# A change to a kernel

A Trainium2 kernel in raw Bass. Each change is traced through the code before it is run; then its result is given, and at the end why.

## The inputs

From the reference program:

~~~python
D_MODEL = 1024
BATCH = 1
SEQ = 256
DEPTH = 2
HEAD_DIM = 64
CHUNK = 64
Q_BLOCK = 128
N_HEADS_A = 8
N_HEADS_B = 8
N_HEADS_C = 8
N_HEADS_D = 8
N_KV_D = 2
LEFT_CHUNKS_C = 8
REL_CLIP = 128
WINDOW_D = 128
WINDOW_CHUNKS_D = WINDOW_D // CHUNK
D_FF = 2816
D_PLE = 256
EPS = 1e-6
NEG = -1e30
A_W = N_HEADS_A * HEAD_DIM
B_W = N_HEADS_B * HEAD_DIM
C_W = N_HEADS_C * HEAD_DIM
D_W = N_HEADS_D * HEAD_DIM
KV_W = N_KV_D * HEAD_DIM
MIX_EVEN = A_W + B_W
MIX_ODD = C_W + D_W
IN_EVEN = 3 * A_W + N_HEADS_A + 3 * B_W
IN_ODD = 3 * C_W + D_W + 2 * KV_W
kernel_name = 'hybrid_streaming_fox_sb_chunk_swa'
_drawn_inputs = setup_inputs
def setup_inputs(seed: int = 0) -> dict:
    key = jax.random.key(seed)
    ks = jax.random.split(key, 24)
    f32 = jnp.float32
    ne = (DEPTH + 1) // 2
    no = DEPTH // 2
    def w(k, shape, fan_in):
        return jax.random.normal(k, shape, f32) * fan_in ** -0.5
    def gain(k, shape):
        return 1.0 + 0.01 * jax.random.normal(k, shape, f32)
    return {
        'x': jax.random.normal(ks[0], (BATCH, SEQ, D_MODEL), f32),
        'p': jax.random.normal(ks[1], (DEPTH, BATCH, SEQ, D_PLE), f32),
        'ln_ffn1': gain(ks[2], (DEPTH, D_MODEL)),
        'w_ffn1_gu': w(ks[3], (DEPTH, D_MODEL, 2 * D_FF), D_MODEL),
        'w_ffn1_down': w(ks[4], (DEPTH, D_FF, D_MODEL), D_FF),
        'ln_mix': gain(ks[5], (DEPTH, D_MODEL)),
        'w_in_even': w(ks[6], (ne, D_MODEL, IN_EVEN), D_MODEL),
        'b_forget': 1.0 + 5.0 * jax.random.uniform(ks[7], (ne, N_HEADS_A), f32),
        'w_out_even': w(ks[8], (ne, MIX_EVEN, D_MODEL), MIX_EVEN),
        'w_in_odd': w(ks[9], (no, D_MODEL, IN_ODD), D_MODEL),
        'rel_bias': 0.1 * jax.random.normal(ks[10], (no, N_HEADS_C, 2 * REL_CLIP + 1), f32),
        'sinks': 0.5 * jax.random.normal(ks[11], (no, N_HEADS_D), f32),
        'w_out_odd': w(ks[12], (no, MIX_ODD, D_MODEL), MIX_ODD),
        'ln_ffn2': gain(ks[13], (DEPTH, D_MODEL)),
        'w_ffn2_gu': w(ks[14], (DEPTH, D_MODEL, 2 * D_FF), D_MODEL),
        'w_ffn2_down': w(ks[15], (DEPTH, D_FF, D_MODEL), D_FF),
        'ln_ple': gain(ks[16], (DEPTH, D_MODEL)),
        'w_ple_gate': w(ks[17], (DEPTH, D_MODEL, D_MODEL), D_MODEL),
        'w_ple_proj': w(ks[18], (DEPTH, D_PLE, D_MODEL), D_PLE),
        'ln_final': gain(ks[19], (D_MODEL,)),
    }
def setup_inputs(seed=0):
    import zlib
    import numpy as np
    out = dict(_drawn_inputs(seed))
    spreads = {}
    factors = {'ln_ffn1': 8.0,
     'ln_mix': 8.0,
     'rel_bias': 31.774,
     'sinks': 7.806,
     'ln_ffn2': 8.0,
     'ln_ple': 64.0,
     'ln_final': 32.215}
    for name, (base, spread) in spreads.items():
        noise = np.random.default_rng([zlib.crc32(name.encode()), seed]).standard_normal(out[name].shape)
        drawn = base * np.exp(spread * noise) if base else spread * noise
        out[name] = __import__('jax').numpy.asarray(drawn.astype(out[name].dtype))
    for name, factor in factors.items():
        out[name] = (out[name] * factor).astype(out[name].dtype)
    return out
~~~

## The kernel

This version passes the check below. Parts that the changes do not touch are left out, as marked.

~~~python
from contextlib import ExitStack
import concourse.bass as bass
from concourse import mybir
ALU = mybir.AluOpType
ACT = mybir.ActivationFunctionType
AX_X = mybir.AxisListType.X
F32 = mybir.dt.float32
F32R = mybir.dt.float32r
BF16 = mybir.dt.bfloat16
I32 = mybir.dt.int32
P = 128
D_MODEL, SEQ, D_FF, D_PLE, DEPTH = 1024, 256, 2816, 256, 2
HD = 64
HEADS = 8
GROUP_W = HEADS * HD
CHUNK = 64
REL_CLIP = 128
KD = D_MODEL // P
KF = D_FF // P
KPLE = D_PLE // P
TOK = SEQ // P
EPS = 1e-6
BIG = 1e30
RING = 4
CH = KD * 256
CH_DOWN = (KF // 2) * P
LOGITS = 3 * P
MAGIC = 0x5F3759DF
NO_SIGN = 0x7FFFFFFF
SCALE = HD ** -0.5
class Phase:
    def __init__(self, kind, layer, which, c0, chunks, units):
        self.kind, self.layer, self.which, self.c0, self.chunks = kind, layer, which, c0, chunks
        self.unit = units
def plan():
    phases, c = [], 0
    for layer in range(DEPTH):
        for kind, which, chunks, unit in (
            ("gu", 0, 2 * KF // 2, CH // 2), ("down", 0, 2 * KD, CH_DOWN // 2),
            ("in", 0, 12 if layer == 0 else 9, CH // 2), ("out", 0, 4, CH // 2),
            ("gu", 1, 2 * KF // 2, CH // 2), ("down", 1, 2 * KD, CH_DOWN // 2),
            ("proj", 0, 1, CH // 2), ("gate", 0, 4, CH // 2),
        ):
            phases.append(Phase(kind, layer, which, c, chunks, unit))
            c += chunks
    return phases, c
# ... lines 47 to 71 left out
PLE_TILES = [("p", m) for m in range(KD)] + [("g", m) for m in range(KD)]
def ple_bank(kind, m):
    return m % 4 if kind == "g" else (m + 4) % 6
def chunk_ends(phases):
    ends, T = [], KD
    for ph in phases:
# ... lines 78 to 96 left out
def trunk(nc, x, p, ln_ffn1, w_ffn1_gu, w_ffn1_down, ln_mix, w_in_even, b_forget, w_out_even, w_in_odd,
# ... lines 98 to 101 left out
    for ph in phases:
# ... lines 103 to 108 left out
    rel_scratch = nc.dram_tensor("rel_scratch", [HEADS, 3 * P], F32)
    with ExitStack() as ctx:
        def sb(name, shape, dt):
            return ctx.enter_context(nc.sbuf_tensor(name, shape, dt))
        def sem(name):
            return ctx.enter_context(nc.semaphore(name))
# ... lines 115 to 118 left out
        with ExitStack() as region:
            osp = region.enter_context(nc.sbuf_tensor("osp", [P, KD, 2, SEQ], F32R))
            qT = region.enter_context(nc.sbuf_tensor("qT", [P, 8, SEQ], F32))
            kT = region.enter_context(nc.sbuf_tensor("kT", [P, 8, SEQ], F32))
            vN = region.enter_context(nc.sbuf_tensor("vN", [P, TOK, 2 * GROUP_W], F32))
        with ExitStack() as region:
            hankel = region.enter_context(nc.sbuf_tensor("hankel", [P, HEADS, 257], F32))
        with ExitStack() as region:
            xin = region.enter_context(nc.sbuf_tensor("xin", [P, TOK, D_MODEL], F32))
            gin = region.enter_context(nc.sbuf_tensor("gin", [P, P], F32))
            proj = region.enter_context(nc.sbuf_tensor("proj", [P, KD, SEQ], F32))
            yT = region.enter_context(nc.sbuf_tensor("yT", [P, KD, SEQ], F32))
            yN = region.enter_context(nc.sbuf_tensor("yN", [P, TOK, D_MODEL], F32))
            rel_sb = region.enter_context(nc.sbuf_tensor("rel_sb", [HEADS, 3 * P], F32))
        hff = sb("hff", [P, KF, 2, SEQ], F32R)
        with ExitStack() as region:
            xsB = region.enter_context(nc.sbuf_tensor("xsB", [P, KD, 2, SEQ], F32R))
        with ExitStack() as region:
            pin = region.enter_context(nc.sbuf_tensor("pin", [P, TOK, D_PLE], F32))
            region.enter_context(nc.sbuf_tensor("pin_pad", [P, 6 * 2 * SEQ - TOK * D_PLE], F32))
            psp = region.enter_context(nc.sbuf_tensor("psp", [P, KPLE, 2, SEQ], F32R))
        bias = sb("bias", [P, HEADS, LOGITS], F32)
        probs = sb("probs", [P, 2, LOGITS], F32)
        probsT = sb("probsT", [P, 2, LOGITS], F32)
        bias_swa = sb("bias_swa", [P, 2, LOGITS], F32)
        mask_causal = sb("mask_causal", [P, LOGITS], F32)
        mask_chunk = sb("mask_chunk", [P, LOGITS], F32)
        dist_swa = sb("dist_swa", [P, LOGITS], F32)
        mask_sb = sb("mask_sb", [P, P], BF16)
        identb = sb("identb", [P, P], BF16)
        ident = sb("ident", [P, P], F32)
        cumtri = sb("cumtri", [P, 2 * P], F32)
        negtri = sb("negtri", [P, P], F32)
        negones = sb("negones", [P, P], F32)
        gains = sb("gains", [P, (4 * DEPTH + 1) * KD], F32)
        gate_n = sb("gate_n", [P, 2, SEQ], F32)
        silu = sb("silu", [P, SEQ], F32)
        hidden = sb("hidden", [P, SEQ], F32)
        tile_s = sb("tile_s", [P, SEQ], F32)
        sq = sb("sq", [P, 2, SEQ], F32)
        sqsum = sb("sqsum", [P, SEQ], F32)
        rstd = sb("rstd", [P, SEQ], F32)
        rdiag = sb("rdiag", [P, TOK, P], F32)
        var = sb("var", [P, 2], F32)
        nhalf = sb("nhalf", [P, 2], F32)
        rcol = sb("rcol", [P, 2], F32)
        rtmp = sb("rtmp", [P, 2], F32)
        wf_raw = sb("wf_raw", [P, KD, HEADS], F32)
        wf = sb("wf", [P, 2, KD, HEADS], F32R)
        bf = sb("bf", [P, HEADS], F32)
        nsink = sb("nsink", [P, HEADS], F32)
        fl = sb("fl", [P, TOK, HEADS], F32)
        fa = sb("fa", [P, TOK, HEADS], F32)
        logf = sb("logf", [P, TOK, HEADS], F32)
        fcum = sb("fcum", [P, TOK, HEADS], F32)
        negmax = sb("negmax", [P, 2, 2], F32)
        rowsum = sb("rowsum", [P, 4, 2], F32)
        sinkexp = sb("sinkexp", [P, 4, 2], F32)
        rinv = sb("rinv", [P, 4, 2], F32)
        ps = ctx.enter_context(nc.psum_tensor("ps", [P, 8, 512], F32))
        BANK_S, BANK_PT, BANK_F = 4, 6, 7
        BANK_O = (3, 7)
        BANK_COL, BANK_ROW = 7, 6
        landed = [sem(f"landed{s}") for s in range(RING)]
        hi = sem("hi")
        lo = sem("lo")
        tile_done = sem("tile_done")
        in_x, in_g, in_p, in_small = sem("in_x"), sem("in_g"), sem("in_p"), sem("in_small")
        in_rel, rel_out, rel_back, rel_ext = sem("in_rel"), sem("rel_out"), sem("rel_back"), sem("rel_ext")
        consts = sem("consts")
        dist_abs, dist_done = sem("dist_abs"), sem("dist_done")
        gains_t, gains_ready = sem("gains_t"), sem("gains_ready")
        gu_norm = sem("gu_norm")
        gu_silu, gu_prod, gu_hi, gu_lo = sem("gu_silu"), sem("gu_prod"), sem("gu_hi"), sem("gu_lo")
        resid, xs_hi, xs_lo = sem("resid"), sem("xs_hi"), sem("xs_lo")
        sq_ready, sq_added = sem("sq_ready"), sem("sq_added")
        col_done, row_done = sem("col_done"), sem("row_done")
        nstep, rcol_ready, rdiag_ready, rstd_ready = sem("nstep"), sem("rcol_ready"), sem("rdiag_ready"), sem("rstd_ready")
        qk_ready, v_ready = sem("qk_ready"), sem("v_ready")
        f_biased = sem("f_biased")
        wf_hi, wf_lo, fl_done, f_step, f_act = sem("wf_hi"), sem("wf_lo"), sem("fl_done"), sem("f_step"), sem("f_act")
        half_resid, tile_half = sem("half_resid"), sem("tile_half")
        fcum_done, fk_done, bias_ready = sem("fcum_done"), sem("fk_done"), sem("bias_ready")
        chunk_bias = sem("chunk_bias")
        swa_bias = sem("swa_bias")
        k_swapped = sem("k_swapped")
        scores_done, logits_ready = sem("scores_done"), sem("logits_ready")
        exp_done, pt_done, pt_ready = sem("exp_done"), sem("pt_done"), sem("pt_ready")
# ... lines 207 to 209 left out
        p_t, p_hi, p_lo = sem("p_t"), sem("p_hi"), sem("p_lo")
        proj_ready, g_norm, g_sig, g_prod = sem("proj_ready"), sem("g_norm"), sem("g_sig"), sem("g_prod")
        y_ready, y_turned, y_low, y_high, stored = sem("y_ready"), sem("y_turned"), sem("y_low"), sem("y_high"), sem("stored")
        N_CONSTS, N_IDENT = 21, 2
        GU_START = 2
        def gu_bank(f):
            return 4 * (f // 2 % 2) + f % 2
        def gain(norm, m):
            col = (norm % 4) * DEPTH * KD + (norm // 4) * KD + m if norm < 4 * DEPTH else 4 * DEPTH * KD + m
            return gains[:, col:col + 1]
        def stream(norm):
            return xsB if norm == 4 else xsA
# ... lines 222 to 225 left out
        def head_q(g):
            _, group, h = heads[g]
            r = HD * (h % 2)
            return slice(r, r + HD), 4 * group + h // 2
        def head_k(g):
            layer, group, h = heads[g]
            if layer == 1 and group == 1:
                return 4 if h // 4 == h % 2 else 5
            return 4 * group + h // 2
        def head_v(g):
            layer, group, h = heads[g]
            return GROUP_W * group + HD * (h // 4 if layer == 1 and group == 1 else h)
        IN_TILES = [in_tiles(layer) for layer in range(DEPTH)]
        FIRST_SLOT = (12, 8)
        SLOTS = 2 * HEADS + 3
        PLE_UNITS = {"p": (0, 1, 0, 1, 0, 1, 0, 0), "g": (1, 1, 1, 1, 1, 1, 1, 0)}
        def in_units(ph, n):
            tiles = IN_TILES[ph.layer]
            ends = n + 1 == len(tiles) or tiles[n + 1][0] > tiles[n][0]
            return 2 * (ph.c0 + tiles[n][0] + RING) + ends
        def in_bank(n):
            return n % 4 if n < 8 else (n - 8) % 3
        def slots(layer, n):
            return (n - FIRST_SLOT[layer],) if n >= FIRST_SLOT[layer] else ()
        def out_slots(layer, m):
            i = len(IN_TILES[layer]) - FIRST_SLOT[layer] + m
            return (i,) if i < SLOTS else ()
        def out_bank(layer, u):
            return (len(IN_TILES[layer]) - 8 + u) % 3
        def is_v(what):
            return what[0] == "v"
        def written(layer, n):
            tiles = [t for i in range(layer) for t in IN_TILES[i]] + IN_TILES[layer][:n + 1]
            v = is_v(tiles[-1][2])
            return (v_ready if v else qk_ready), sum(is_v(t[2]) == v for t in tiles)
        def last_written(layer, want):
            return written(layer, max(n for n, t in enumerate(IN_TILES[layer]) if want(t[2], t[3])))
# ... lines 263 to 287 left out
            def load(ph, r, c, lap=0):
                if not (isinstance(lap, int) and c < RING):
                    sp.wait_ge(lo, 2 * (c - RING) + 2 + 2 * RING * lap)
                k, n = (KF // 2, P) if ph.kind == "down" else (KPLE, D_MODEL) if ph.kind == "proj" else (KD, 256)
                dst = raw[:, c % RING, 0:k * n].rearrange("p (k n) -> p k n", k=k)
                sp.dma_start(dst, weight_source(ph, r)).then_inc(landed[c % RING], 16)
# ... lines 294 to 325 left out
        def _(pool):
            made = [0]
            def const(ins):
                made[0] += 1
                ins.then_inc(consts, 1)
            def settle():
                pool.wait_ge(consts, made[0])
# ... lines 333 to 363 left out
            def squares(norm):
                for m in range(KD):
                    R = KD * norm + m
                    pool.wait_ge(sq_ready, R + 1)
                    if m == 0:
                        if norm:
                            pool.wait_ge(col_done, norm)
                        pool.tensor_copy(sqsum[:], sq[:, R % 2]).then_inc(sq_added, 1)
                    else:
                        pool.wait_ge(sq_added, R)
                        pool.tensor_tensor(sqsum[:], sqsum[:], sq[:, R % 2], ALU.add).then_inc(sq_added, 1)
            settle()
            squares(0)
            pool.wait_ge(dist_abs, 1)
            pool.wait_ge(sq_added, KD)
            for rows, col, n in ((0, CHUNK, CHUNK), (0, P, CHUNK), (0, 2 * P + CHUNK, CHUNK), (CHUNK, P, P)):
                pool.memset(dist_swa[rows:rows + CHUNK, col:col + n], BIG * 100).then_inc(dist_done, 1)
            pool.wait_ge(dist_done, 4)
            for norm in range(1, 6):
# ... lines 383 to 390 left out
            for h in range(HEADS):
                g = 3 * HEADS + h
                if h >= 2:
                    pool.wait_ge(logits_ready, 2 * (soft_no[g - 2] + 1))
                pool.tensor_scalar(bias_swa[:, h % 2], dist_swa[:], 2.0 ** -(h + 1), None, ALU.mult).then_inc(swa_bias, 1)
            for norm in range(6, 9):
                squares(norm)
        @block.scalar
        def _(act):
            ptr = [0]
            def split_unit(u, ph, lap=0):
                c, half = u // 2, u % 2
                s, n = c % RING, ph.unit
                if half == 0:
                    act.wait_ge(landed[s], 16 * (c // RING + 1) + 16 * lap)
                    if c >= RING:
                        act.wait_ge(tile_done, tile_end[c - RING] + 2 * RING * lap)
                act.activation(wsp[:, s, 0, half * n:(half + 1) * n], raw[:, s, half * n:(half + 1) * n],
                               ACT.Copy).then_inc(hi, 1)
            def phase_of(u):
                return [ph for ph in phases if ph.c0 <= u // 2][-1]
            def advance(to):
                while ptr[0] < min(to, 2 * n_chunks):
                    split_unit(ptr[0], phase_of(ptr[0]))
                    ptr[0] += 1
            state = {"T": 0}
            def hidden_step(F, f, units):
                units[0]()
                act.wait_ge(gu_norm, F + 1 + GU_START)
                act.activation(silu[:], gate_n[:, 0], ACT.Silu).then_inc(gu_silu, 1)
                units[1]()
                act.wait_ge(gu_prod, F + 1)
                act.activation(hff[:, f, 0, :], hidden[:], ACT.Copy).then_inc(gu_hi, 1)
            def gate_up(ph):
                F0, c0 = ph.F0, ph.c0
                advance(2 * (c0 + RING))
                def straight(f):
                    def unit():
                        split_unit(ptr[0], phase_of(ptr[0]))
                        ptr[0] += 1
                    if F0 + f == 0:
                        act.wait_ge(rel_out, 16)
                    hidden_step(F0 + f, f, (unit, unit))
                for f in range(2):
                    straight(f)
                laps = (ph.chunks - 6) // RING
                with act.Fori(0, laps) as i:
                    for j in range(RING):
                        f = 2 + j
                        units = tuple((lambda q=ptr[0] + 2 * j + h: split_unit(q, ph, lap=i)) for h in range(2))
                        hidden_step(F0 + f + RING * i, RING * i + f, units)
                ptr[0] += 2 * RING * laps
                for f in range(2 + RING * laps, KF):
                    straight(f)
                state["T"] += 2 * KF
            def next_tile():
                state["T"] += 1
                act.wait_ge(tile_done, state["T"])
            def new_stream(norm, m):
                R = KD * norm + m
                act.wait_ge(resid, R + 1)
                if norm < 8:
                    act.activation(stream(norm)[:, m, 0, :], xT[:, m], ACT.Copy, scale=gain(norm, m)).then_inc(xs_hi, 1)
                if R >= 2:
                    act.wait_ge(sq_added, R - 1)
                act.activation(sq[:, R % 2], xT[:, m], ACT.Square).then_inc(sq_ready, 1)
                if norm == 8:
                    act.activation(yT[:, m], xT[:, m], ACT.Copy, scale=gain(norm, m)).then_inc(y_ready, 1)
            nc.scalar.preload_act_table_set("silu_and_others")
            act.dma_start(wf_raw[:], w_in_even[0].rearrange("(k p) n -> p k n", p=P)[:, :, 3 * GROUP_W:3 * GROUP_W + HEADS]).then_inc(in_small, 16)
            act.dma_start(bf[:], b_forget.broadcast_to([P, HEADS])).then_inc(in_small, 16)
            act.dma_start(nsink[:], sinks.broadcast_to([P, HEADS])).then_inc(in_small, 16)
            state["T"] += KD
            act.wait_ge(gains_ready, 1)
# ... lines 465 to 471 left out
            act.wait_ge(in_small, 48)
            act.activation(wf[:, 0], wf_raw[:], ACT.Copy).then_inc(wf_hi, 1)
            act.wait_ge(rel_ext, 1)
            act.dma_start(rel_scratch.ap(), rel_sb[:]).then_inc(rel_out, 16)
            advance(2 * RING)
            def down(ph, norm):
                for m in range(KD):
                    state["T"] += 1
                    new_stream(norm, m)
                    if m < KD - 1:
                        advance(2 * (ph.c0 + 2 * m + 6))
            def mixer_in(ph, norm):
                if ph.layer == 1:
                    act.wait_ge(tile_done, state["T"])
                    src = bass.AP(rel_scratch, 0, [[1, P], [3 * P, HEADS], [1, 257]])
                    act.dma_start(hankel[:], src).then_inc(rel_back, 16)
# ... lines 488 to 513 left out
            def attention_step(layer, i):
                first, n = 2 * HEADS * layer, 2 * HEADS
                g = first + i
                if i < n:
# ... lines 518 to 529 left out
                    else:
                        k = stick_no[g]
                        act.wait_ge(sb_abs, k + 1)
                        act.activation(probs[:, s], probs[:, s], ACT.Exp, scale=-1.0).then_inc(sb_e, 1)
                        act.wait_ge(sb_e, k + 1)
                        act.activation(probs[:, s], probs[:, s], ACT.Ln, bias=1.0).then_inc(sb_log, 1)
                if 1 <= i <= n and not is_sb[g - 1]:
                    b = soft_no[g - 1]
                    act.wait_ge(pt_done, b + 1)
                    if g - 1 >= 2:
                        act.wait_ge(pv_done, g - 2)
                    act.activation(probsT[:, (g - 1) % 2], ps[:, BANK_PT, 0:LOGITS], ACT.Copy).then_inc(pt_ready, 1)
                if 1 <= i <= n and is_sb[g - 1]:
                    k = stick_no[g - 1]
                    act.wait_ge(incl_done, k + 1)
                    if g - 1 >= 2:
                        act.wait_ge(pv_done, g - 2)
                    act.activation(probsT[:, (g - 1) % 2], ps[:, BANK_S + (g - 1) % 2, 0:LOGITS], ACT.Exp).then_inc(sb_a, 1)
                if 3 <= i and (g - 3) % 2 == 1:
                    pair = (g - 3) // 2
                    act.wait_ge(pv_done, 2 * pair + 2)
                    act.activation(osp[:, pair % KD, 0, :], ps[:, BANK_O[pair % 2], 0:SEQ], ACT.Copy).then_inc(os_hi, 1)
            def mixer_out(ph, norm):
                for m in range(KD):
# ... lines 554 to 563 left out
                act.wait_ge(p_t, ph.layer + 1)
                act.activation(psp[:, :, 0, :], ps[:, 5, :].rearrange("p (k t) -> p k t", k=KPLE), ACT.Copy).then_inc(p_hi, 1)
            def ple(ph_proj, norm):
                layer = ph_proj.layer
                advance(2 * (ph_proj.c0 + 2))
                nc.scalar.preload_act_table_set("sigmoid_and_others")
                for kind, m in PLE_TILES:
                    next_tile()
                    if kind == "p":
                        act.activation(proj[:, m], ps[:, ple_bank(kind, m), 0:SEQ], ACT.Copy).then_inc(proj_ready, 1)
                    else:
                        act.wait_ge(g_norm, KD * layer + m + 1)
# ... lines 576 to 596 left out
            for t in range(TOK):
                act.wait_ge(y_turned, TOK + t + 1)
                act.activation(yN[:, t, 512:1024], ps[:, t, :], ACT.Copy, scale=rcol[:, t:t + 1]).then_inc(y_high, 1)
        @block.vector
        def _(dve):
            ptr = [0]
            def split_unit(u, ph, lap=0):
                c, half = u // 2, u % 2
                s, n = c % RING, ph.unit
                sl = slice(half * n, (half + 1) * n)
                dve.wait_ge(hi, u + 1 + 2 * RING * lap)
                dve.tensor_tensor(wsp[:, s, 1, sl], raw[:, s, sl], wsp[:, s, 0, sl].bitcast(F32), ALU.subtract).then_inc(lo, 1)
            def phase_of(u):
                return [ph for ph in phases if ph.c0 <= u // 2][-1]
            def advance(to):
                while ptr[0] < min(to, 2 * n_chunks):
                    split_unit(ptr[0], phase_of(ptr[0]))
                    ptr[0] += 1
            state = {"T": 0, "n": 0, "o": 0, "h": 0}
            def hidden_step(F, T, b, f, units):
                dve.wait_ge(tile_done, T)
                dve.tensor_tensor(gate_n[:], ps[:, b:b + 3:2, 0:SEQ], rstd[:].unsqueeze(1).broadcast_to([P, 2, SEQ]),
                                  ALU.mult).then_inc(gu_norm, 1)
                units[0]()
                dve.wait_ge(gu_silu, F + 1)
                dve.wait_ge(gu_norm, F + 1 + GU_START)
                dve.tensor_tensor(hidden[:], silu[:], gate_n[:, 1], ALU.mult).then_inc(gu_prod, 1)
                units[1]()
                dve.wait_ge(gu_prod, F + 1)
                dve.wait_ge(gu_hi, F + 1)
                dve.tensor_tensor(hff[:, f, 1, :], hidden[:], hff[:, f, 0, :].bitcast(F32), ALU.subtract).then_inc(gu_lo, 1)
            def gate_up(ph):
                F0, T0 = ph.F0, state["T"]
                advance(2 * (ph.c0 + RING))
                def straight(f):
                    def unit():
                        split_unit(ptr[0], phase_of(ptr[0]))
                        ptr[0] += 1
                    hidden_step(F0 + f, T0 + 4 * (f // 2) + f % 2 + 3, gu_bank(f), f, (unit, unit))
                for f in range(2):
                    straight(f)
                laps = (ph.chunks - 6) // RING
                with dve.Fori(0, laps) as i:
                    for j in range(RING):
                        f = 2 + j
                        units = tuple((lambda q=ptr[0] + 2 * j + h: split_unit(q, ph, lap=i)) for h in range(2))
                        hidden_step(F0 + f + RING * i, T0 + 4 * (f // 2) + f % 2 + 3 + 2 * RING * i, gu_bank(f),
                                    RING * i + f, units)
                ptr[0] += 2 * RING * laps
                for f in range(2 + RING * laps, KF):
                    straight(f)
                state["T"] += 2 * KF
            def next_tile():
                state["T"] += 1
                dve.wait_ge(tile_done, state["T"])
            def low_part(norm, m):
                R = KD * norm + m
                if norm == 8:
                    return
                dve.wait_ge(xs_hi, R + 1)
                xs = stream(norm)
                dve.wait_ge(resid, R + 1)
                dve.scalar_tensor_tensor(xs[:, m, 1, :], xT[:, m], gain(norm, m), xs[:, m, 0, :].bitcast(F32),
                                         ALU.mult, ALU.subtract).then_inc(xs_lo, 1)
            def inverse_root(norm):
                def step(ins):
                    state["n"] += 1
                    ins.then_inc(nstep, 1)
                    dve.wait_ge(nstep, state["n"])
                dve.wait_ge(col_done, norm + 1)
                step(dve.tensor_scalar(var[:], ps[:, BANK_COL, 0:TOK], 1.0 / D_MODEL, EPS, ALU.mult, ALU.add))
# ... lines 668 to 671 left out
                    step(dve.tensor_tensor(rtmp[:], rcol[:], rcol[:], ALU.mult))
                    step(dve.tensor_tensor(rtmp[:], rtmp[:], nhalf[:], ALU.mult))
                    step(dve.scalar_tensor_tensor(rcol[:], rtmp[:], 1.5, rcol[:], ALU.add, ALU.mult))
                step(dve.tensor_tensor(rtmp[:], rcol[:], rcol[:], ALU.mult))
                step(dve.tensor_tensor(rtmp[:], rtmp[:], nhalf[:], ALU.mult))
                last = dve.scalar_tensor_tensor(rcol[:], rtmp[:], 1.5, rcol[:], ALU.add, ALU.mult)
                last.then_inc(rcol_ready, 1)
                dve.wait_ge(rcol_ready, norm + 1)
                if norm == 8:
                    return
                for t in range(TOK):
                    dve.tensor_scalar(rdiag[:, t], ident[:], rcol[:, t:t + 1], None, ALU.mult).then_inc(rdiag_ready, 1)
                dve.wait_ge(row_done, norm + 1)
                dve.tensor_scalar(rstd[:], ps[:, BANK_ROW, 0:SEQ], -1.0, None, ALU.mult).then_inc(rstd_ready, 1)
                dve.wait_ge(rstd_ready, norm + 1)
            dve.memset(rtmp[:], 0.0).then_inc(gu_norm, GU_START)
            dve.wait_ge(gains_t, 1)
            dve.tensor_copy(gains[:], ps[:, 6, 0:(4 * DEPTH + 1) * KD]).then_inc(gains_ready, 1)
            dve.wait_ge(gains_ready, 1)
            for m in range(KD):
                dve.wait_ge(tile_done, m + 1)
                dve.tensor_copy(xT[:, m], ps[:, m % 4, 0:SEQ]).then_inc(resid, 1)
                if m:
                    low_part(0, m - 1)
                if m in (2, 5):
                    advance(ptr[0] + 1)
            low_part(0, KD - 1)
            advance(4)
            state["T"] = KD
            dve.wait_ge(consts, N_CONSTS)
            dve.tensor_scalar(dist_swa[:].bitcast(I32), dist_swa[:].bitcast(I32), NO_SIGN, None, ALU.bitwise_and).then_inc(dist_abs, 1)
            dve.wait_ge(in_small, 48)
            dve.tensor_scalar(nsink[:], nsink[:], -1.0, None, ALU.mult).then_inc(f_step, 1)
            dve.wait_ge(wf_hi, 1)
            dve.tensor_tensor(wf[:, 1], wf_raw[:], wf[:, 0].bitcast(F32), ALU.subtract).then_inc(wf_lo, 1)
            dve.wait_ge(in_rel, 16)
            dve.tensor_copy(rel_sb[:, 257:], rel_sb[:, 256:257].broadcast_to([HEADS, 3 * P - 257])).then_inc(rel_ext, 1)
            def down(ph, norm):
                for m in range(KD):
                    next_tile()
                    dve.scalar_tensor_tensor(tile_s[:], ps[:, m % 2, 0:SEQ], 0.5, xT[:, m], ALU.mult, ALU.add).then_inc(tile_half, 1)
                    state["h"] += 1
                    dve.wait_ge(tile_half, state["h"])
                    dve.scalar_tensor_tensor(xT[:, m], ps[:, m % 2, SEQ:], 0.5, tile_s[:], ALU.mult, ALU.add).then_inc(resid, 1)
                    if m < KD - 1:
                        advance(ptr[0] + 1)
                    low_part(norm, m)
                    if m < KD - 1:
                        advance(2 * (ph.c0 + 2 * m + 6))
            def forget_gate():
# ... lines 722 to 730 left out
                dve.wait_ge(f_biased, 2)
                dve.tensor_scalar(fa[:].bitcast(I32), fl[:].bitcast(I32), NO_SIGN, None, ALU.bitwise_and).then_inc(f_step, 1)
                dve.wait_ge(f_act, 2)
                dve.scalar_tensor_tensor(logf[:], fl[:], 0.0, fa[:], ALU.min, ALU.subtract).then_inc(f_step, 1)
            def mixer_in(ph, norm):
                for n, (chunk, col, what, idx, scale) in enumerate(IN_TILES[ph.layer]):
# ... lines 737 to 740 left out
                    if not is_v(what):
                        dst = (qT if what == "q" else kT)[:, idx, :]
                        dve.scalar_tensor_tensor(dst, ps[:, bank, 0:SEQ], scale, rstd[:], ALU.mult, ALU.mult).then_inc(qk_ready, 1)
                    if not slots(ph.layer, n):
                        advance(in_units(ph, n))
# ... lines 746 to 751 left out
                    if ph.layer == 0 and 4 <= n < 4 + HEADS:
# ... lines 753 to 757 left out
                        dve.scalar_tensor_tensor(bias[:, h, P:], fk, fcum[:, 1, h:h + 1], mask_causal[:, P:],
                                                 ALU.subtract, ALU.add).then_inc(bias_ready, 1)
                    for i in slots(ph.layer, n):
                        attention_step(ph.layer, i, in_units(ph, n - 1))
            def attention_step(layer, i, units):
# ... lines 763 to 767 left out
                if i < n:
                    _, group, h = heads[g]
                    dve.wait_ge(scores_done, g + 1)
                    S = ps[:, BANK_S + s, 0:LOGITS]
# ... lines 772 to 776 left out
                    if not is_sb[g]:
# ... lines 778 to 781 left out
                        B = bias_swa[:, h % 2] if g >= 3 * HEADS else bias[:, h]
# ... lines 783 to 787 left out
                    else:
                        dve.tensor_scalar(probs[:, s].bitcast(I32), S.bitcast(I32), NO_SIGN, None, ALU.bitwise_and).then_inc(sb_abs, 1)
                advance(units)
                if i < n and not is_sb[g]:
                    def step(ins):
                        state["o"] += 1
                        ins.then_inc(norm_step, 1)
                        dve.wait_ge(norm_step, state["o"])
                    slot = g % 4
                    if g >= 3 * HEADS:
# ... lines 798 to 805 left out
                if i < n and is_sb[g]:
                    dve.wait_ge(sb_log, stick_no[g] + 1)
                    dve.scalar_tensor_tensor(probs[:, s], S, 0.0, probs[:, s], ALU.max, ALU.add).then_inc(sb_sp, 1)
                if 3 <= i and (g - 3) % 2 == 1:
                    pair = (g - 3) // 2
                    dve.wait_ge(os_hi, pair + 1)
                    dve.tensor_tensor(osp[:, pair % KD, 1, :], ps[:, BANK_O[pair % 2], 0:SEQ], osp[:, pair % KD, 0, :].bitcast(F32),
                                      ALU.subtract).then_inc(os_lo, 1)
            def mixer_out(ph, norm):
                for m in range(KD):
                    for i in out_slots(ph.layer, m):
                        attention_step(ph.layer, i, 2 * (ph.c0 + RING) - (m == 0))
                    next_tile()
                    dve.tensor_tensor(xT[:, m], ps[:, out_bank(ph.layer, m), 0:SEQ], xT[:, m], ALU.add).then_inc(half_resid, 1)
                    advance(2 * (ph.c0 + RING))
                for m in range(KD):
                    next_tile()
                    dve.wait_ge(half_resid, KD * ph.layer + m + 1)
                    dve.tensor_tensor(xT[:, m], ps[:, out_bank(ph.layer, KD + m), 0:SEQ], xT[:, m], ALU.add).then_inc(resid, 1)
                    if m:
                        low_part(norm, m - 1)
# ... lines 827 to 832 left out
            def ple(ph_proj, norm):
# ... lines 834 to 836 left out
                for kind, m in PLE_TILES:
# ... lines 838 to 840 left out
                    if kind == "g":
                        dve.tensor_tensor(tile_s[:], ps[:, ple_bank(kind, m), 0:SEQ], rstd[:], ALU.mult).then_inc(g_norm, 1)
                    if (kind, m) != ("g", KD - 1):
                        advance(ptr[0] + due)
                        due = PLE_UNITS[kind][m]
                    if kind == "g":
# ... lines 847 to 849 left out
                        dve.wait_ge(g_prod, KD * layer + m + 1)
                        dve.tensor_tensor(xT[:, m], xT[:, m], silu[:], ALU.add).then_inc(resid, 1)
                        if m:
                            low_part(norm, m - 1)
# ... lines 854 to 872 left out
            for t in range(TOK):
                dve.wait_ge(y_turned, t + 1)
                dve.tensor_scalar(yN[:, t, 0:512], ps[:, 4 + t, :], rcol[:, t:t + 1], None, ALU.mult).then_inc(y_low, 1)
        @block.tensor
        def _(pe):
            reader = {}
            def reuse(bank):
                if bank in reader:
                    pe.wait_ge(*reader[bank])
            def product(bank, weights, moving, first, last, ready=None):
                whi, wlo = weights
                if ready is not None:
                    pe.wait_ge(*ready)
                out_ = ps[:, bank, 0:SEQ]
                pe.matmul(out_, whi, moving[:, 0, :], start=first, stop=False)
                pe.matmul(out_, whi, moving[:, 1, :], start=False, stop=False)
                return pe.matmul(out_, wlo, moving[:, 0, :], start=False, stop=last)
            def wide_product(bank, weights, moving, first, last, ready=None):
                whi, wlo = weights
                if ready is not None:
                    pe.wait_ge(*ready)
                pe.matmul(ps[:, bank, :], whi, moving.rearrange("p s t -> p (s t)"), start=first, stop=False)
                return pe.matmul(ps[:, bank, SEQ:], wlo, moving[:, 0, :], start=False, stop=last)
            def chunk_w(slot, k, col, width=256):
                base = k * width + col
                return wsp[:, slot, 0, base:base + P], wsp[:, slot, 1, base:base + P]
            def tile8(bank, slot, col, xs, xs_base=None, sem_=None):
                for k in range(KD):
                    ready = (sem_, xs_base + k + 1) if xs_base is not None else None
                    mm = product(bank, chunk_w(slot, k, col), xs[:, k], k == 0, k == KD - 1, ready)
                mm.then_inc(tile_done, 1)
                return mm
            def column_sums(norm):
                pe.wait_ge(sq_added, KD * (norm + 1))
                if norm in (2, 6):
                    pe.wait_ge(os_lo, KD * (1 + norm // 6))
                for t in range(TOK):
                    mm = pe.matmul(ps[:, BANK_COL, t:t + 1], sqsum[:, t * P:(t + 1) * P], cumtri[:, 2 * P - 1:2 * P],
                                   start=True, stop=True)
                mm.then_inc(col_done, 1)
            def spread_rows(norm):
                if norm == 2 or norm == 6:
                    pe.wait_ge(pt_ready, soft_no[-1] + 1 if norm == 6 else HEADS)
                for t in range(TOK):
                    pe.wait_ge(rdiag_ready, 2 * norm + t + 1)
                    mm = pe.matmul(ps[:, BANK_ROW, t * P:(t + 1) * P], negones[:], rdiag[:, t], start=True, stop=True)
                mm.then_inc(row_done, 1)
            def chunk_ready(c, lap=0):
                pe.wait_ge(lo, 2 * c + 2 + 2 * RING * lap)
            def gate_up(ph, norm):
                c0, F0 = ph.c0, ph.F0
                xs = stream(norm)
                for r in range(2):
                    chunk_ready(c0 + r)
                    for n in range(2):
                        bank = 2 * r + n
                        reuse(bank)
                        tile8(bank, (c0 + r) % RING, n * P, xs, KD * norm if (r, n) == (0, 0) else None, xs_lo)
                        if (r, n) == (0, 0):
                            column_sums(norm)
                        if (r, n) == (1, 0):
                            spread_rows(norm)
                pe.wait_ge(rstd_ready, norm + 1)
                if ph.which == 1:
                    pe.wait_ge(p_lo, ph.layer + 1)
                with pe.Fori(0, (ph.chunks - 2) // RING) as i:
                    for r in range(RING):
                        c, pair = c0 + 2 + r, 1 + r // 2
                        chunk_ready(c, lap=i)
                        for n in range(2):
                            if r % 2 == 0:
                                pe.wait_ge(gu_norm, F0 + 2 * (pair - 2) + n + 1 + GU_START + RING * i)
                            tile8(gu_bank(2 * pair) + 2 * (r % 2) + n, c % RING, n * P, xs)
                for b in range(4):
                    reader[b] = (gu_norm, F0 + KF - 1 + b % 2 + GU_START)
            def down(ph, norm):
                half = KF // 2
                R0 = KD * (norm + 1)
                def row_tile(m, lap=0):
                    bank = m % 2
                    for part in range(2):
                        c = ph.c0 + 2 * m + part
                        chunk_ready(c, lap)
                        for k in range(half):
                            f = part * half + k
                            ready = (gu_lo, ph.F0 + f + 1) if m == 0 else None
                            mm = wide_product(bank, chunk_w(c % RING, k, 0, P), hff[:, f], f == 0, f == KF - 1, ready)
                    mm.then_inc(tile_done, 1)
                for m in range(2):
                    reuse(m)
                    row_tile(m)
                with pe.Fori(0, KD // 2 - 1) as i:
                    for m in (2, 3):
                        pe.wait_ge(resid, R0 + m - 1 + 2 * i)
                        row_tile(m, lap=i)
                for b in range(2):
                    reader[b] = (resid, R0 + KD - 1 + b)
            def token_tile(out_, t, xs, weights):
                for k in range(KD):
                    w = weights(k)
                    xhi, xlo = xs[:, k, 0, t * P:(t + 1) * P], xs[:, k, 1, t * P:(t + 1) * P]
                    pe.matmul(out_, xhi, w[:, 0], start=k == 0, stop=False)
                    pe.matmul(out_, xhi, w[:, 1], start=False, stop=False)
                    mm = pe.matmul(out_, xlo, w[:, 0], start=False, stop=k == KD - 1)
                return mm
            def forget_logits(xs):
                pe.wait_ge(wf_lo, 1)
                for t in range(TOK):
                    out_ = ps[:, BANK_F, 2 * HEADS * t:2 * HEADS * (t + 1)]
                    for k in range(KD):
                        mm = pe.matmul(out_, xs[:, k, 0, t * P:(t + 1) * P], wf[:, :, k, :], start=k == 0, stop=True,
                                       skip_group_check=k > 0)
                        mm = pe.matmul(out_[:, 0:HEADS], xs[:, k, 1, t * P:(t + 1) * P], wf[:, 0, k, :], start=False,
                                       stop=True, skip_group_check=True)
                mm.then_inc(fl_done, 1)
            def forget_sums():
                tri, ones = cumtri[:, 0:P], cumtri[:, P:]
                pe.wait_ge(f_step, 3)
                pe.matmul(ps[:, BANK_F, 0:HEADS], tri, logf[:, 0], start=True, stop=True)
                pe.matmul(ps[:, BANK_F, HEADS:2 * HEADS], ones, logf[:, 0], start=True, stop=False)
                pe.matmul(ps[:, BANK_F, HEADS:2 * HEADS], tri, logf[:, 1], start=False, stop=True).then_inc(fcum_done, 1)
            def forget_keys(h):
                bank = BANK_S + h % 2
                if h >= 2:
                    pe.wait_ge(bias_ready, h - 1)
                pe.matmul(ps[:, bank, P:SEQ], logf[:, 1, h:h + 1].broadcast_to([P, P]), cumtri[:, 0:P], start=True, stop=True)
                pe.matmul(ps[:, bank, 0:SEQ], logf[:, 0, h:h + 1].broadcast_to([P, P]), cumtri[:], start=False, stop=True,
                          skip_group_check=True).then_inc(fk_done, 1)
            def mixer_in(ph, norm):
                xs = stream(norm)
                for n, (chunk, col, what, idx, scale) in enumerate(IN_TILES[ph.layer]):
# ... lines 1004 to 1008 left out
                    else:
                        t, w = (idx[2], 256) if what == "v" else (idx, P)
                        view = wsp[:, c % RING, :, 0:KD * 256].rearrange("p s (k n) -> p s k n", k=KD)
                        token_tile(ps[:, bank, 0:w], t, xs, lambda k: view[:, :, k, col:col + w]).then_inc(tile_done, 1)
                    reader[bank] = written(ph.layer, n)
                    if n == 0:
# ... lines 1015 to 1025 left out
            def scores(g):
                layer, group, h = heads[g]
                s, (rows, qt), kt = g % 2, head_q(g), head_k(g)
                S = ps[:, BANK_S + s]
# ... lines 1030 to 1041 left out
                else:
# ... lines 1043 to 1045 left out
                    mm = pe.matmul(S[:, 2 * P:LOGITS], kT[rows, kt, P:SEQ], qT[rows, qt, P:SEQ], start=False, stop=True,
                                   skip_group_check=True)
                mm.then_inc(scores_done, 1)
            def middle(g):
                s = g % 2
                if not is_sb[g]:
# ... lines 1052 to 1054 left out
                    for b in range(3):
                        mm = pe.transpose(ps[:, BANK_PT, b * P:(b + 1) * P], probs[:, s, b * P:(b + 1) * P], ident[:])
                    mm.then_inc(pt_done, 1)
                else:
                    S, sp_ = ps[:, BANK_S + s], probs[:, s]
# ... lines 1060 to 1064 left out
            def values(g):
# ... lines 1066 to 1078 left out
                else:
                    pe.wait_ge(os_lo, pair - 1)
                V = vN[:, :, v:v + HD]
                O = ps[rows, BANK_O[pair % 2], :]
                pe.matmul(O[:, 0:SEQ], V[:, 0], probsT[:, s, 0:SEQ], start=True, stop=False)
                pe.matmul(O[:, P:SEQ], V[:, 1], probsT[:, s, SEQ:LOGITS], start=False, stop=True).then_inc(pv_done, 1)
            def attention_step(layer, i, norm, tile=None):
                first, n = 2 * HEADS * layer, 2 * HEADS
# ... lines 1087 to 1105 left out
            def out_half(ph, m, half, norm):
                bank, c = out_bank(ph.layer, KD * half + m), ph.c0 + m // 2
                chunk_ready(c)
                reuse(bank)
                for k in range(KD // 2):
                    f = KD // 2 * half + k
                    ready = (os_lo, KD * ph.layer + f + 1) if m == 0 else None
                    mm = product(bank, chunk_w(c % RING, f, (m % 2) * P), osp[:, f], k == 0, k == KD // 2 - 1, ready)
                mm.then_inc(tile_done, 1)
                reader[bank] = (half_resid, KD * ph.layer + m + 1) if half == 0 else (resid, KD * (norm + 1) + m + 1)
# ... lines 1116 to 1150 left out
            G = (4 * DEPTH + 1) * KD
# ... lines 1152 to 1176 left out
            def result(half):
                for t in range(TOK):
                    bank = (4, 0)[half] + t
                    reuse(bank)
                    for j in range(4):
                        m = 4 * half + j
                        pe.wait_ge(y_ready, m + 1)
                        mm = pe.transpose(ps[:, bank, j * P:(j + 1) * P], yT[:, m, t * P:(t + 1) * P], ident[:])
                    mm.then_inc(y_turned, 1)
# ... lines 1186 to 1188 left out
_INS = ['x', 'p', 'ln_ffn1', 'w_ffn1_gu', 'w_ffn1_down', 'ln_mix', 'w_in_even', 'b_forget', 'w_out_even', 'w_in_odd',
        'rel_bias', 'sinks', 'w_out_odd', 'ln_ffn2', 'w_ffn2_gu', 'w_ffn2_down', 'ln_ple', 'w_ple_gate', 'w_ple_proj',
        'ln_final']
def kernel(**inputs):
# ... lines 1193 to 1198 left out
    for name in _INS:
        a = _np.ascontiguousarray(inputs[name])
        arrays[f"in_{name}_dram"] = a
        args.append(nc.dram_tensor(f"in_{name}_dram", a.shape, _mybir.dt.from_np(a.dtype), kind="ExternalInput").ap())
    args.append(nc.dram_tensor("out_0_dram", (1, SEQ, D_MODEL), _mybir.dt.float32, kind="ExternalOutput").ap())
# ... lines 1204 to 1207 left out
~~~

## The check

Each version is built for the chip and then run in the instruction-level simulator with its race detector on. The run must end, and the outputs must be finite and agree with the reference within bounds. A version can fail by a data race, a semaphore race, a deadlock, NaN or inf, wrong values, a read of memory that it has not written, or a refusal by the build. The simulator fills memory that was never written with NaN and refuses most reads of bytes that still belong to an earlier tile.

## Change 1, to the kernel above

~~~diff
--- before.py
+++ after.py
@@ -156,6 +156,7 @@
         hidden = sb("hidden", [P, SEQ], F32)
         tile_s = sb("tile_s", [P, SEQ], F32)
         sq = sb("sq", [P, 2, SEQ], F32)
+        cross = sq
         sqsum = sb("sqsum", [P, SEQ], F32)
         rstd = sb("rstd", [P, SEQ], F32)
         rdiag = sb("rdiag", [P, TOK, P], F32)
@@ -188,7 +189,7 @@
         consts = sem("consts")
         dist_abs, dist_done = sem("dist_abs"), sem("dist_done")
         gains_t, gains_ready = sem("gains_t"), sem("gains_ready")
-        gu_norm = sem("gu_norm")
+        gu_cross, gu_sum, gu_norm = sem("gu_cross"), sem("gu_sum"), sem("gu_norm")
         gu_silu, gu_prod, gu_hi, gu_lo = sem("gu_silu"), sem("gu_prod"), sem("gu_hi"), sem("gu_lo")
         resid, xs_hi, xs_lo = sem("resid"), sem("xs_hi"), sem("xs_lo")
         sq_ready, sq_added = sem("sq_ready"), sem("sq_added")
@@ -414,15 +415,17 @@
                     split_unit(ptr[0], phase_of(ptr[0]))
                     ptr[0] += 1
             state = {"T": 0}
-            def hidden_step(F, f, units):
+            def hidden_step(F, T, b, f, units):
+                act.wait_ge(tile_done, T)
+                act.activation(cross[:], ps[:, b:b + 3:2, SEQ:], ACT.Copy).then_inc(gu_cross, 1)
                 units[0]()
-                act.wait_ge(gu_norm, F + 1 + GU_START)
+                act.wait_ge(gu_norm, F + 1)
                 act.activation(silu[:], gate_n[:, 0], ACT.Silu).then_inc(gu_silu, 1)
                 units[1]()
                 act.wait_ge(gu_prod, F + 1)
                 act.activation(hff[:, f, 0, :], hidden[:], ACT.Copy).then_inc(gu_hi, 1)
             def gate_up(ph):
-                F0, c0 = ph.F0, ph.c0
+                F0, c0, T0 = ph.F0, ph.c0, state["T"]
                 advance(2 * (c0 + RING))
                 def straight(f):
                     def unit():
@@ -430,7 +433,7 @@
                         ptr[0] += 1
                     if F0 + f == 0:
                         act.wait_ge(rel_out, 16)
-                    hidden_step(F0 + f, f, (unit, unit))
+                    hidden_step(F0 + f, T0 + 4 * (f // 2) + f % 2 + 3, gu_bank(f), f, (unit, unit))
                 for f in range(2):
                     straight(f)
                 laps = (ph.chunks - 6) // RING
@@ -438,7 +441,8 @@
                     for j in range(RING):
                         f = 2 + j
                         units = tuple((lambda q=ptr[0] + 2 * j + h: split_unit(q, ph, lap=i)) for h in range(2))
-                        hidden_step(F0 + f + RING * i, RING * i + f, units)
+                        hidden_step(F0 + f + RING * i, T0 + 4 * (f // 2) + f % 2 + 3 + 2 * RING * i, gu_bank(f),
+                                    RING * i + f, units)
                 ptr[0] += 2 * RING * laps
                 for f in range(2 + RING * laps, KF):
                     straight(f)
@@ -615,11 +619,14 @@
             state = {"T": 0, "n": 0, "o": 0, "h": 0}
             def hidden_step(F, T, b, f, units):
                 dve.wait_ge(tile_done, T)
-                dve.tensor_tensor(gate_n[:], ps[:, b:b + 3:2, 0:SEQ], rstd[:].unsqueeze(1).broadcast_to([P, 2, SEQ]),
+                dve.wait_ge(gu_cross, F + 1)
+                dve.tensor_tensor(cross[:], ps[:, b:b + 3:2, 0:SEQ], cross[:], ALU.add).then_inc(gu_sum, 1)
+                dve.wait_ge(gu_sum, F + 1 + GU_START)
+                dve.tensor_tensor(gate_n[:], cross[:], rstd[:].unsqueeze(1).broadcast_to([P, 2, SEQ]),
                                   ALU.mult).then_inc(gu_norm, 1)
                 units[0]()
                 dve.wait_ge(gu_silu, F + 1)
-                dve.wait_ge(gu_norm, F + 1 + GU_START)
+                dve.wait_ge(gu_norm, F + 1)
                 dve.tensor_tensor(hidden[:], silu[:], gate_n[:, 1], ALU.mult).then_inc(gu_prod, 1)
                 units[1]()
                 dve.wait_ge(gu_prod, F + 1)
@@ -684,7 +691,7 @@
                 dve.wait_ge(row_done, norm + 1)
                 dve.tensor_scalar(rstd[:], ps[:, BANK_ROW, 0:SEQ], -1.0, None, ALU.mult).then_inc(rstd_ready, 1)
                 dve.wait_ge(rstd_ready, norm + 1)
-            dve.memset(rtmp[:], 0.0).then_inc(gu_norm, GU_START)
+            dve.memset(rtmp[:], 0.0).then_inc(gu_sum, GU_START)
             dve.wait_ge(gains_t, 1)
             dve.tensor_copy(gains[:], ps[:, 6, 0:(4 * DEPTH + 1) * KD]).then_inc(gains_ready, 1)
             dve.wait_ge(gains_ready, 1)
@@ -896,10 +903,10 @@
             def chunk_w(slot, k, col, width=256):
                 base = k * width + col
                 return wsp[:, slot, 0, base:base + P], wsp[:, slot, 1, base:base + P]
-            def tile8(bank, slot, col, xs, xs_base=None, sem_=None):
+            def tile8(bank, slot, col, xs, xs_base=None, sem_=None, form=product):
                 for k in range(KD):
                     ready = (sem_, xs_base + k + 1) if xs_base is not None else None
-                    mm = product(bank, chunk_w(slot, k, col), xs[:, k], k == 0, k == KD - 1, ready)
+                    mm = form(bank, chunk_w(slot, k, col), xs[:, k], k == 0, k == KD - 1, ready)
                 mm.then_inc(tile_done, 1)
                 return mm
             def column_sums(norm):
@@ -927,7 +934,8 @@
                     for n in range(2):
                         bank = 2 * r + n
                         reuse(bank)
-                        tile8(bank, (c0 + r) % RING, n * P, xs, KD * norm if (r, n) == (0, 0) else None, xs_lo)
+                        tile8(bank, (c0 + r) % RING, n * P, xs, KD * norm if (r, n) == (0, 0) else None, xs_lo,
+                              form=wide_product)
                         if (r, n) == (0, 0):
                             column_sums(norm)
                         if (r, n) == (1, 0):
@@ -941,10 +949,10 @@
                         chunk_ready(c, lap=i)
                         for n in range(2):
                             if r % 2 == 0:
-                                pe.wait_ge(gu_norm, F0 + 2 * (pair - 2) + n + 1 + GU_START + RING * i)
-                            tile8(gu_bank(2 * pair) + 2 * (r % 2) + n, c % RING, n * P, xs)
+                                pe.wait_ge(gu_sum, F0 + 2 * (pair - 2) + n + 1 + GU_START + RING * i)
+                            tile8(gu_bank(2 * pair) + 2 * (r % 2) + n, c % RING, n * P, xs, form=wide_product)
                 for b in range(4):
-                    reader[b] = (gu_norm, F0 + KF - 1 + b % 2 + GU_START)
+                    reader[b] = (gu_sum, F0 + KF - 1 + b % 2 + GU_START)
             def down(ph, norm):
                 half = KF // 2
                 R0 = KD * (norm + 1)
~~~

### Trace

1. Hunks in order.
 - `cross = sq`: a second name for the SBUF tile [P, 2, SEQ].
 - Semaphores `gu_cross` and `gu_sum` join `gu_norm`.
 - ACT `hidden_step` takes `T, b`. It waits on `tile_done`, copies columns SEQ: of two banks into `cross`, and waits `gu_norm >= F + 1`.
 - ACT `gate_up`: `T0 = state["T"]`, with T and bank passed in `straight` and in the Fori.
 - DVE `hidden_step`: waits `gu_cross`, adds columns 0:SEQ into `cross` (`gu_sum`), then multiplies into `gate_n` (`gu_norm`).
 - The `rtmp` memset gives its 2 to `gu_sum`.
 - `tile8` gets `form`; `gate_up` passes `wide_product` twice.
 - PE bank waits and `reader[0..3]` move to `gu_sum`.

2. Does the arithmetic still hold three products? `wide_product` writes whi·[xhi|xlo] over 512 columns, then adds wlo·xhi at `SEQ:`. Columns 0:256 hold hi·hi and columns 256:512 hold hi·lo + lo·hi. Their sum is what `product` made. `xs[:, k]` is [P, 2, SEQ], so "p s t -> p (s t)" is contiguous with 512 columns. That is one 2 KiB bank, the limit the Trainium skill's PSUM page gives for a matmul output. At k = 0, `start=True` covers the whole bank; the second matmul has `start=False` and adds at SEQ:. No second group opens in that bank meanwhile. Columns 0:SEQ never see a matmul with `stop=True`. The same page says last_mm has no hardware effect, and `down` has DVE read `ps[:, m % 2, 0:SEQ]` from the same function, so the check accepts that form.

3. Tile numbers and banks. PE order is T0+1..T0+4 into banks 0, 1, 2, 3, then 4, 5, 6, 7. At f=0, T = T0+3 and `b:b+3:2` is 0, 2: written by tiles 1 and 3. At f=1, T0+4 and banks 1, 3. At f=2, b=4, T0+7: banks 4, 6 come from tiles 5 and 7. At f=5, T0+12, banks 5, 7, inside eight. Lap i adds 8 tiles and 4 to f; the last lap, i=3, has f=14..17 and leaves 18..21 to `straight`. For f=21, T = T0+40+1+3 = T0+44 = 2·KF. ACT now passes the same expression as DVE.

4. Is ACT's `state["T"]` right at each entry? At first it is 8, from `state["T"] += KD`. `gate_up` adds 44 and `down` adds 8. The counting in `mixer_out` and part of `mixer_in` is left out. Printed `ple` calls `next_tile()` and then reads PSUM, and `mixer_in` of layer 1 waits `tile_done, state["T"]`, so the count already had to be kept through those phases. No printed line shows a miscount.

5. Does the first `cross` write hit squares that Pool still reads? Pool reads `sq[:, R % 2]` for 8 rows per norm. PE runs `column_sums(norm)`, which waits `sq_added >= KD * (norm + 1)`, after tile (0,0) and before tile (0,1). ACT waits for T0+3, which cannot arrive before that wait passes. With norm 0, `sq_added >= 8` precedes tile 10 and ACT waits for 11. The alias is ordered on entry.

6. And on exit? In `down`, `new_stream` writes `sq[:, R % 2]` again. DVE's last read of `cross` is the `gate_n` multiply, which increments `gu_norm`. ACT waited `gu_norm >= F + 1` in that same step, then `gu_prod`. The Square comes later on ACT's stream, so DVE's read and in-place write are complete.

7. Between steps: ACT rewrites `cross` in step F+1 only after step F's `gu_norm` and `gu_prod`. On DVE, the add waits `gu_cross >= F + 1`, and the multiply waits `gu_sum >= F + 1 + GU_START`; the Trainium skill's VectorE page warns that a same-engine read after write needs the semaphore, and it is present. `gate_n` rewritten by step F+1: ACT's silu read is behind `gu_silu`, and DVE's own read behind `gu_prod`.

8. Counts of the moved 2. `gu_sum` is 2 + steps; `gu_norm` is now steps. Both ACT and DVE dropped `GU_START` on `gu_norm`. Each semaphore has one incrementing engine, and every increment is in sequence. No printed line later relies on `gu_norm` for the `rtmp` memset before `inverse_root`; those waits came after it. Lines inside `inverse_root` are left out, but its steps use `nstep`.

9. Can PE overwrite a bank before both halves are read? Lap 0, pair 1, n=0 waits F0+1 and n=1 waits F0+2, satisfied on entry, since `gu_sum` then stands at F0+2 with the memset's 2. Pair 2, n=0 waits F0+3, meaning f=0 is summed, freeing banks 0 and 2; n=1 waits F0+4, freeing 1 and 3. Lap 4, pair 1 waits F0+17 and F0+18, so f=14 and f=15 are summed: `gu_bank(14)` = 4, right. The sum itself waits `gu_cross`, so ACT's upper-half read is covered too. `reader[0]` = F0+23 means f=20 is done, and `reader[1]` = F0+24 means f=21.

10. Bank collision between readers? ACT reads a pair, DVE reads it only after `gu_cross`. While ACT copies banks 0 and 2, PE writes 3, 4, 5, 6 or 7, and DVE may read 7 or 6 in `inverse_root`. No shared bank.

11. Upper halves that now get written: bank 6 is held by `rstd_ready`, bank 7 by the column read before `rcol`, bank 5 after p by `p_lo`, bank 3 after attention by the `os_lo` waits in `out_half`. Banks 0..3 use `reuse`. The new columns fall under the same waits.

12. Does ACT's earlier wait close a cycle? Before step f, ACT has split chunks through c0+3+f; T at f needs chunk c0+2·(f//2)+1, no more than c0+f+1. f=4 needs tiles 9..11, needing sums of f=0 and 1, already behind it. Tile 3 comes before `spread_rows`, so it needs neither `rdiag_ready` nor `rstd_ready`; tile 4 needs `rdiag_ready`, which DVE supplies before its own `gate_up`. The chain always moves downward.

13. Legality: ACT reads fp32 PSUM and writes SBUF; DVE has one PSUM input and one SBUF input, exact-overlap output. Copy is in every table set. No SBUF is added.

14. The forecast is a pass. The riskiest new access is ACT's write of `cross` over `sq`, closed by `pe.wait_ge(sq_added, KD * (norm + 1))` ahead of tile T0+3. The remaining doubt is ACT's tile count across left-out lines.

Verdict before the run: it passes the check (chance of passing: 90 in 100).

### Result

The version passed the check. It also gave the right result on a Trainium2 chip.

## Why change 1 passed

A near version failed with a data race:

~~~text
RaceCondition: Single-core race (core 0)
WRITE(probsT) without proper synchronization with prior op WRITE(psp) which is DVE instruction #422, but this WRITE is only synchronized with DVE instructions through #421.
Prior Instruction I-3531 : DVE TensorTensor wait:S[p_hi]>=1 out=[dt.float32r@psp_set+256:[[1024, 128], [512, 2], [1, 256]]] in=[dt.float32@ps_set+2560:[[4096, 128], [1, 512]], dt.float32@psp_set:[[1024, 128], [512, 2], [1, 256]]] op=AluOpType.subtract  update:S[p_lo]++1
[cut]
~~~

From that version to this one:

~~~diff
--- before.py
+++ after.py
@@ -153,9 +153,9 @@
         gains = sb("gains", [P, (4 * DEPTH + 1) * KD], F32)
         gate_n = sb("gate_n", [P, 2, SEQ], F32)
-        gate_sum, cross = probs[:, :, 0:SEQ], probsT[:, :, 0:SEQ]
         silu = sb("silu", [P, SEQ], F32)
         hidden = sb("hidden", [P, SEQ], F32)
         tile_s = sb("tile_s", [P, SEQ], F32)
         sq = sb("sq", [P, 2, SEQ], F32)
+        cross = sq
         sqsum = sb("sqsum", [P, SEQ], F32)
         rstd = sb("rstd", [P, SEQ], F32)
@@ -418,5 +418,5 @@
             def hidden_step(F, T, b, f, units):
                 act.wait_ge(tile_done, T)
-                act.activation(cross, ps[:, b:b + 3:2, SEQ:], ACT.Copy).then_inc(gu_cross, 1)
+                act.activation(cross[:], ps[:, b:b + 3:2, SEQ:], ACT.Copy).then_inc(gu_cross, 1)
                 units[0]()
                 act.wait_ge(gu_norm, F + 1)
@@ -621,7 +621,7 @@
                 dve.wait_ge(tile_done, T)
                 dve.wait_ge(gu_cross, F + 1)
-                dve.tensor_tensor(gate_sum, ps[:, b:b + 3:2, 0:SEQ], cross, ALU.add).then_inc(gu_sum, 1)
+                dve.tensor_tensor(cross[:], ps[:, b:b + 3:2, 0:SEQ], cross[:], ALU.add).then_inc(gu_sum, 1)
                 dve.wait_ge(gu_sum, F + 1 + GU_START)
-                dve.tensor_tensor(gate_n[:], gate_sum, rstd[:].unsqueeze(1).broadcast_to([P, 2, SEQ]),
+                dve.tensor_tensor(gate_n[:], cross[:], rstd[:].unsqueeze(1).broadcast_to([P, 2, SEQ]),
                                   ALU.mult).then_inc(gu_norm, 1)
                 units[0]()
~~~

The easiest place to break is the buffer that ACT fills with the upper halves, `act.activation(cross[:], ps[:, b:b + 3:2, SEQ:], ACT.Copy)`. It runs at the head of each hidden step, before any wait on DVE in that step, so the bytes must be free by then. With `cross = sq` the earlier users are ACT's own Squares and Pool's sums. PE runs `pe.wait_ge(sq_added, KD * (norm + 1))` in `column_sums` after the first tile, and ACT waits for the third tile, `tile_done` at T0+3. Pool has therefore read all eight rows.

The near version put `cross` in `probsT[:, :, 0:SEQ]`. The message reports WRITE(probsT) against the earlier WRITE(psp) by DVE #422, the `p_lo` subtract. `psp` belongs to a region whose addresses later tiles take again: by the printed sizes it covers floats 3072 to 4096 from the region's start, and `probsT`, after `bias` (3072) and `probs` (768), starts at float 3840, so the two share 256 floats per partition. `p_lo` is awaited in `gate_up` by PE only, `pe.wait_ge(p_lo, ph.layer + 1)`, and after the first four tiles, while ACT needs only tile three; ACT's write was thus ordered through DVE #421 only. `sq` lies outside that overlay. The rule, that a write by one engine must be synchronized with another engine's prior write of the same bytes, comes from the message.

The trace in hindsight. The forecast was right. Steps 5 to 7 decided it: entry, exit and reuse of `cross` over `sq` are each ordered by a printed wait. Step 12 holds: `advance(2 * (c0 + RING))` gives c0+3 before f=0, each step adds two units, one chunk, and for f=4 T is T0+4·2+0+3 = T0+11. Step 3 is false in "At f=5, T0+12, banks 5, 7": `gu_bank(5)` is 4 * (5 // 2 % 2) + 5 % 2 = 1, so f=5 reads banks 1 and 3, which tiles 10 and 12 wrote. The slip does not touch the forecast, because ACT and DVE both take the bank from `gu_bank(f)`. Step 4 rested on left-out counting in `mixer_in` and `mixer_out`; the pass settles that doubt for the simulator, and the chip result was right too.

To carry over. When a scratch buffer is laid over an existing tile, check every earlier user of those bytes, including tiles of other names in an overlaid region, for a wait that reaches the new writer's engine before its first write.
